# A change to a kernel

A Trainium2 kernel in raw Bass. Each change is traced through the code before it is run; then its result is given, and at the end why.

## The inputs

From the reference program:

~~~python
D_MODEL = 1024
BATCH = 1
SEQ = 256
DEPTH = 2
CHUNK = 64
Q_BLOCK = 128
SPARSE_Q_BLOCK = 64
D_MIX = D_MODEL
D_A = D_MIX // 2
D_B = D_MIX - D_A
HEAD_DIM = 64
A_HEADS = D_A // HEAD_DIM
B_HEADS = D_B // (2 * HEAD_DIM)
B_VDIM = 2 * HEAD_DIM
IDX_HEADS = 4
IDX_DIM = 64
TOPK_MAX = 256
ROPE_THETA = 500000.0
ROT_DIM = HEAD_DIM // 4
EPS = 1e-6
D_PLE = 256
NEG_INF = -1e30
D_IN = 3 * D_A + IDX_HEADS * IDX_DIM + IDX_DIM + IDX_HEADS + D_A + 4 * D_B
kernel_name = "hybrid_dsa_diffattn_sandwich_ple"
_drawn_inputs = setup_inputs
def setup_inputs(seed: int = 0) -> dict:
    key = jax.random.key(seed)
    ks = jax.random.split(key, 14)
    f32 = jnp.float32
    def nrm(k, shape, scale):
        return jax.random.normal(k, shape, f32) * scale
    return {
        "x": nrm(ks[0], (BATCH, SEQ, D_MODEL), 1.0),
        "p": nrm(ks[1], (DEPTH, BATCH, SEQ, D_PLE), 1.0),
        "pre_norm_g": 1.0 + nrm(ks[2], (DEPTH, D_MODEL), 0.02),
        "w_in": nrm(ks[3], (DEPTH, D_MODEL, D_IN), D_MODEL ** -0.5),
        "w_out": nrm(ks[4], (DEPTH, D_MIX, D_MODEL), D_MIX ** -0.5),
        "post_norm_g": 1.0 + nrm(ks[5], (DEPTH, D_MODEL), 0.02),
        "lambda_q1": nrm(ks[6], (DEPTH, HEAD_DIM), 0.1),
        "lambda_k1": nrm(ks[7], (DEPTH, HEAD_DIM), 0.1),
        "lambda_q2": nrm(ks[8], (DEPTH, HEAD_DIM), 0.1),
        "lambda_k2": nrm(ks[9], (DEPTH, HEAD_DIM), 0.1),
        "subln_g": 1.0 + nrm(ks[10], (DEPTH, B_VDIM), 0.02),
        "w_ple_gate": nrm(ks[11], (DEPTH, D_MODEL, D_MODEL), D_MODEL ** -0.5),
        "w_ple_proj": nrm(ks[12], (DEPTH, D_PLE, D_MODEL), D_PLE ** -0.5),
        "ple_norm_g": 1.0 + nrm(ks[13], (DEPTH, D_MODEL), 0.02),
    }
def setup_inputs(seed=0):
    import zlib
    import numpy as np
    out = dict(_drawn_inputs(seed))
    spreads = {}
    factors = {}
    for name, (base, spread) in spreads.items():
        noise = np.random.default_rng([zlib.crc32(name.encode()), seed]).standard_normal(out[name].shape)
        drawn = base * np.exp(spread * noise) if base else spread * noise
        out[name] = __import__('jax').numpy.asarray(drawn.astype(out[name].dtype))
    for name, factor in factors.items():
        out[name] = (out[name] * factor).astype(out[name].dtype)
    return out
~~~

## The kernel

This version passes the check below. Parts that the changes do not touch are left out, as marked.

~~~python
import math
from contextlib import ExitStack
import concourse.bass as bass
from concourse import mybir
DEPTH, SEQ, D_MODEL, D_PLE = 2, 256, 1024, 256
P = 128
NB = SEQ // P
KT = D_MODEL // P
HEAD = 64
CHUNK = 64
TOPK = min(256, SEQ // 4)
D_HALF = D_MODEL // 2
A_HEADS, B_HEADS, IDX_HEADS = 8, 4, 4
ROT = HEAD // 4
EPS = 1e-6
# ... lines 16 to 19 left out
N = 512
_sizes = [D_HALF, D_HALF, D_HALF, IDX_HEADS * HEAD, HEAD, IDX_HEADS, D_HALF, D_HALF, D_HALF, D_HALF, D_HALF]
_off = [sum(_sizes[:i]) for i in range(len(_sizes))]
COL = dict(QA=_off[0], KA=_off[1], VA=_off[2], IDX=_off[3], GA=_off[6], QB=_off[7], KB=_off[8], VB=_off[9],
           GB=_off[10])
KU = 2
IN_CHUNKS = ["IDX", "QB", "KB", "VB", "QA", "KA", "VA", "GA", "GB"]
UNITS = [("PLE", n, 0, KU, N) for n in range(2)]
# ... lines 28 to 31 left out
U = len(UNITS)
# ... lines 33 to 36 left out
UQ = KT // KU
B0_ORDER = [("PLE", 0), ("PLE", 1)] + [(c, 0) for c in IN_CHUNKS] + [("WO", 0), ("WO", 1), ("WG", 0), ("WG", 1)]
RAW_SLOTS, SLOTS = 5, 9
UE = KU * N
def layer_steps(L):
    out = []
    def mms(chunk, order, side):
        for i, (u, b) in enumerate(order):
            out.append(("mm", FIRST[chunk] + u, b))
# ... lines 46 to 96 stand in the diff
    last_use = {}
    for pos, (L, s) in enumerate(steps):
        if s[0] == "mm":
# ... lines 100 to 106 stand in the diff
    fp32, f32r, bf16 = mybir.dt.float32, mybir.dt.float32r, mybir.dt.bfloat16
    ALU, ACT, AX = mybir.AluOpType, mybir.ActivationFunctionType, mybir.AxisListType
    STEPS, SPLITS = all_steps()
    ctx = ExitStack()
    with ctx:
        def sb(name, shape, dt=fp32):
            return ctx.enter_context(nc.sbuf_tensor(name, shape, dt))
        def sem(name):
            return ctx.enter_context(nc.semaphore(name))
        raw = sb("raw", [P, RAW_SLOTS, UE])
        w_hi = sb("w_hi", [P, SLOTS, UE], f32r)
        w_lo = sb("w_lo", [P, SLOTS, UE], f32r)
        resid = sb("resid", [P, NB, D_MODEL])
        work = sb("work", [P, NB, D_MODEL])
        act_hi = sb("act_hi", [P, NB, KT, P], f32r)
        act_lo = sb("act_lo", [P, NB, KT, P], f32r)
        p_raw = sb("p_raw", [P, NB, D_PLE])
        p_hi = sb("p_hi", [P, NB, D_PLE // P, P], f32r)
        p_lo = sb("p_lo", [P, NB, D_PLE // P, P], f32r)
        emb = sb("emb", [P, NB, D_MODEL])
# ... lines 127 to 131 left out
        y_mix = [qT[g][:, :, :].rearrange("p j t -> p (j t)").rearrange("p (b n) -> p b n", b=NB) for g in range(2)]
        probs = sb("probs", [P, 4, N])
        pT = sb("pT", [P, 3, 4, P])
# ... lines 135 to 140 left out
        junk = sb("junk", [P, D_MODEL], bf16)
        g_pre = sb("g_pre", [P, D_MODEL])
        g_post = sb("g_post", [P, D_MODEL])
        g_ple = sb("g_ple", [P, D_MODEL])
        g_sub = sb("g_sub", [P, P])
        g_subs = sb("g_subs", [P, P])
        lam_in = sb("lam_in", [P, 4, HEAD])
        lam_prod = sb("lam_prod", [P, 2, HEAD])
# ... lines 149 to 156 stand in the diff
        top8 = sb("top8", [P, 8])
        neg_max = sb("neg_max", [P, 2, 4])
        row_sum = sb("row_sum", [P, 2, NB, 8])
        row_rec = sb("row_rec", [P, 2, NB, 8])
        mix_c = sb("mix_c", [P, 4])
        ssq = sb("ssq", [P, 3, NB, 2])
        var = sb("var", [P, 3, NB])
        rstd = sb("rstd", [P, 3, NB])
        ssq_h = sb("ssq_h", [P, NB, B_HEADS])
        var_h = sb("var_h", [P, NB, B_HEADS])
        rstd_h = sb("rstd_h", [P, NB, B_HEADS])
        scale_h = sb("scale_h", [P, NB, B_HEADS])
        minus_half = sb("minus_half", [P, B_HEADS])
        proj = [ctx.enter_context(nc.psum_tensor(f"proj{i}", [P, N], fp32)) for i in range(4)]
        sc = [ctx.enter_context(nc.psum_tensor(f"sc{i}", [P, N], fp32)) for i in range(2)]
        tr = ctx.enter_context(nc.psum_tensor("tr", [P, N], fp32))
        pv = ctx.enter_context(nc.psum_tensor("pv", [P, N], fp32))
        raw_in = [sem(f"raw_in{i}") for i in range(RAW_SLOTS)]
        hi_done, lo_done = sem("hi_done"), sem("lo_done")
# ... lines 176 to 183 stand in the diff
        rstd_done = [sem(f"rstd_done{i}") for i in range(3)]
        h_done, x1_done, x2_done = sem("h_done"), sem("x1_done"), sem("x2_done")
        t8_done, at_hi, at_lo = sem("t8_done"), sem("at_hi"), sem("at_lo")
        ptr_done, p_hi_done, p_lo_done = sem("ptr_done"), sem("p_hi_done"), sem("p_lo_done")
        ple_out = sem("ple_out")
        idx_out, z_out, v_out = sem("idx_out"), sem("z_out"), sem("v_out")
        rope_idx, rope_z = sem("rope_idx"), sem("rope_z")
        tr_done, tr_out = sem("tr_done"), sem("tr_out")
        dots_done, relu_done, score_done = sem("dots_done"), sem("relu_done"), sem("score_done")
        mask_done = sem("mask_done")
        s_done, max_done, exp_done, mix_done = (sem(n) for n in ("s_done", "max_done", "exp_done", "mix_done"))
        pv_done, pv_out = sem("pv_done"), sem("pv_out")
        sqh_done, varh_done, rstdh_done = sem("sqh_done"), sem("varh_done"), sem("rstdh_done")
        sig_done, glu_done, y_done = sem("sig_done"), sem("glu_done"), sem("y_done")
        wo_scaled, wg_sig, e_done = sem("wo_scaled"), sem("wg_sig"), sem("e_done")
        lam_sum, lam_exp, lam_done = sem("lam_sum"), sem("lam_exp"), sem("lam_done")
        dve_chain, pool_chain = sem("dve_chain"), sem("pool_chain")
        stored = sem("stored")
        def bank_of(chunk, n, b):
            if chunk == "PLE":
                return 2 * (1 - n) + b
            if chunk in ("WO", "WG"):
                return (2 if b == 0 else 0) + n
            return 2 * (IN_CHUNKS.index(chunk) % 2) + b
        def wait_sum(eng, L, chunk, n, b):
            if b == 0:
                eng.wait_ge(b0_done, L * len(B0_ORDER) + B0_ORDER.index((chunk, n)) + 1)
            else:
                eng.wait_ge(unit_used, L * U + LAST_OF[chunk, n] + 1)
        Z_ORDER = ["QB", "KB", "QA", "KA"]
# ... lines 214 to 216 left out
        tr_steps = [s for s in layer_steps(0) if s[0] in ("TI", "T", "PT")]
# ... lines 218 to 220 left out
        def s_task(i):
            g, r = divmod(i, 6)
            if r < 2:
                return g, 0, list(range(r, 8, 2)), P
            q, odd = divmod(r - 2, 2)
            return g, 1, [4 * q + odd, 4 * q + odd + 2], SEQ
        def pt_task(n):
            si = [0, 2, 4, 6, 7, 8, 9, 10, 11][n]
            g, b, maps, keys = s_task(si)
            return g, b, [(m // 2 if g == 0 else m, kt, si, j * keys + kt * P)
                          for j, m in enumerate(maps) for kt in range(b + 1)]
# ... lines 232 to 235 left out
        PV_GROUP = [(0, 0, [0]), (0, 1, [1, 2]), (1, 0, [3, 4]), (1, 1, [5, 6, 7, 8])]
        T8_BASE = dict(h=0, y=4, x=8)
        def t8_index(kind, b, half):
            return T8_BASE[kind] + 2 * b + half
# ... lines 240 to 247 stand in the diff
                if chunk == "PLE":
                    src = w_ple_proj[L, :, n * N:(n + 1) * N]
                elif chunk == "WO":
                    src = w_out[L, k0 * P:(k0 + nk) * P, n * N:(n + 1) * N]
                elif chunk == "WG":
                    src = w_ple_gate[L, k0 * P:(k0 + nk) * P, n * N:(n + 1) * N]
                else:
                    src = w_in[L, k0 * P:(k0 + nk) * P, COL[chunk]:COL[chunk] + cols]
                if g >= RAW_SLOTS:
# ... lines 257 to 266 stand in the diff
            def link(ins):
                chain[0] += 1
                ins.then_inc(pool_chain, 1)
                pool.wait_ge(pool_chain, chain[0])
# ... lines 271 to 290 stand in the diff
            nc.gpsimd.tensor_copy(ident16[:, :], ident[:, :]).then_inc(const_done, 1)
# ... lines 292 to 301 stand in the diff
                    pool.wait_ge(*rot_user[0])
                rot_user[0] = (done, value)
                lo_half, hi_half = view[:, :, 0:ROT // 2], view[:, :, ROT // 2:ROT]
                def table(t, cols):
                    return t[:, b:b + 1, cols].to_broadcast([P, heads, cols.stop - cols.start])
                nc.gpsimd.tensor_tensor(rot_a[:, 0:heads, :], view[:, :, 0:ROT], table(cos2, slice(0, ROT)), ALU.mult)
                nc.gpsimd.tensor_tensor(rot_b[:, 0:heads, 0:ROT // 2], hi_half, table(sin2, slice(0, ROT // 2)),
                                        ALU.mult)
                link(nc.gpsimd.tensor_tensor(rot_b[:, 0:heads, ROT // 2:ROT], lo_half,
                                             table(sin2, slice(ROT // 2, ROT)), ALU.mult))
                nc.gpsimd.tensor_tensor(view[:, :, 0:ROT], rot_a[:, 0:heads, :], rot_b[:, 0:heads, :],
                                        ALU.add).then_inc(done, 1)
            def inv_sqrt(i, L, b):
                pool.wait_ge(var_done[i], L * 2 + b + 1)
                nc.gpsimd.tensor_tensor(rstd[:, i, b:b + 1], var[:, i, b:b + 1], minus_half[:, 0:1],
                                        ALU.pow).then_inc(rstd_done[i], 1)
            for pos, (L, s) in enumerate(STEPS):
                kind = s[0]
                if kind == "mm":
                    chunk, n, k0, nk, cols = UNITS[s[1]]
# ... lines 322 to 324 left out
                    if chunk == "IDX":
                        pool.wait_ge(idx_out, L * 2 + b + 1)
                        rope_rows(z_idx[:, b, :].rearrange("p (h d) -> p h d", d=HEAD), 6, b, rope_idx,
                                  L * 2 + b + 1)
                    elif chunk in Z_ORDER:
# ... lines 330 to 361 stand in the diff
            def copy(dst, src, scale=1.0):
                return nc.scalar.activation(dst, src, ACT.Copy, scale=scale)
            junk_user = [None]
            def junk_free(sem_, value):
                if junk_user[0]:
                    act.wait_ge(*junk_user[0])
                junk_user[0] = (sem_, value)
            def square_resid(L, b):
# ... lines 370 to 375 stand in the diff
                    act.wait_ge(raw_in[g % RAW_SLOTS], 16 * (g // RAW_SLOTS + 1))
                    if g >= SLOTS:
                        act.wait_ge(unit_used, g - SLOTS + 1)
                    copy(w_hi[:, g % SLOTS, 0:nk * cols], raw[:, g % RAW_SLOTS, 0:nk * cols]).then_inc(hi_done, 1)
                kind = s[0]
                if kind == "mm":
                    chunk, n, k0, nk, cols = UNITS[s[1]]
                    b = s[2]
                    if s[1] != LAST_OF[chunk, n] or chunk in ("WO", "WG"):
                        continue
                    ps = proj[bank_of(chunk, n, b)]
# ... lines 387 to 393 stand in the diff
                        copy(z_idx[:, b, 0:nqk], ps[:, 0:nqk])
                        copy(z_idx[:, b, nqk:nqk + HEAD], ps[:, 4 * HEAD:nqk])
# ... lines 396 to 398 left out
                    elif chunk in ("VB", "VA"):
                        copy(v_all[:, b, int(chunk == "VA"), :], ps[:, :]).then_inc(v_out, 1)
                    else:
                        if chunk == "GB":
                            act.wait_ge(y_done, L * 4 + b + 1)
                        else:
                            if L > 0:
# ... lines 406 to 420 stand in the diff
                    act.wait_ge(t8_done, L * 12 + i + 1)
                    copy(act_hi[:, s[2], 4 * s[3]:4 * s[3] + 4, :].rearrange("p k t -> p (k t)"),
                         sc[s[3]][:, :]).then_inc(at_hi, 1)
                elif kind == "TI":
# ... lines 425 to 428 left out
                elif kind == "T":
# ... lines 430 to 440 left out
                elif kind == "S":
# ... lines 442 to 446 left out
                    elif i - 4 in PT_OF_S:
                        act.wait_ge(tr_done, tr_index(L, ("PT", PT_OF_S[i - 4])))
# ... lines 449 to 455 left out
                    last.then_inc(exp_done, 1)
                elif kind == "PT":
# ... lines 458 to 461 left out
                    copy(pT[:, n % 3, :, :].rearrange("p t q -> p (t q)"), tr[:, :]).then_inc(tr_out, 1)
                elif kind == "PV":
                    for g, b, members in PV_GROUP:
                        if g == 0 and s[1] == members[-1]:
                            act.wait_ge(pv_done, L * 9 + members[-1] + 1)
                            act.wait_ge(mix_done, L * 3 + (1 if b == 0 else 3))
                            junk_free(sqh_done, L * 2 + b + 1)
                            for h in range(B_HEADS):
                                last = nc.scalar.activation(junk[:, h * P:(h + 1) * P], pv[:, h * P:(h + 1) * P],
                                                            ACT.Square, scale=row_rec[:, 0, b, 2 * h:2 * h + 1],
# ... lines 472 to 495 stand in the diff
        def _(dve):
            chain = [0]
            def link(ins):
                chain[0] += 1
                ins.then_inc(dve_chain, 1)
                dve.wait_ge(dve_chain, chain[0])
            def lambda_of(L):
                lam_init = 0.8 - 0.6 * math.exp(-0.3 * L)
                dve.wait_ge(small_in, 16 * 5 * (L + 1))
                link(nc.vector.tensor_tensor(lam_prod[:, :, :], lam_in[:, 0:2, :], lam_in[:, 2:4, :], ALU.mult))
                nc.vector.tensor_reduce(lam_s[:, :], lam_prod[:, :, :], AX.X, ALU.add).then_inc(lam_sum, 1)
                nc.vector.tensor_scalar(g_subs[:, :], g_sub[:, :], 1.0 - lam_init, None, ALU.mult)
                dve.wait_ge(lam_exp, L + 1)
# ... lines 509 to 515 stand in the diff
                else:
                    nc.vector.tensor_scalar(var[:, i, b:b + 1], ssq[:, i, b, 0:1], EPS, None, ALU.add)\
                        .then_inc(var_done[i], 1)
            for pos, (L, s) in enumerate(STEPS):
                for g in SPLITS[pos]:
                    nk, cols = UNITS[g % U][3:]
                    dve.wait_ge(hi_done, g + 1)
                    nc.vector.tensor_tensor(w_lo[:, g % SLOTS, 0:nk * cols], raw[:, g % RAW_SLOTS, 0:nk * cols],
# ... lines 524 to 526 left out
                if kind == "mm":
                    chunk, n, k0, nk, cols = UNITS[s[1]]
# ... lines 529 to 531 left out
                    g = int(chunk == "GA")
                    i = L * 4 + (0 if g else 2) + b + 1
                    dve.wait_ge(sig_done, i)
                    nc.vector.tensor_tensor(gate[:, b, :], proj[bank_of(chunk, n, b)][:, :], gate[:, b, :], ALU.mult)\
                        .then_inc(glu_done, 1)
                    dve.wait_ge(glu_done, i)
                    dve.wait_ge(pv_out, L * 4 + 2 * g + b + 1)
# ... lines 539 to 554 stand in the diff
                    i = t8_index(s[1], s[2], s[3])
                    dve.wait_ge(at_hi, L * 12 + i + 1)
                    nc.vector.tensor_tensor(act_lo[:, s[2], 4 * s[3]:4 * s[3] + 4, :].rearrange("p k t -> p (k t)"),
# ... lines 558 to 565 stand in the diff
                        continue
                    keys = (b + 1) * P
                    dve.wait_ge(relu_done, L * 4 + s[1] + 1)
                    for h in range(IDX_HEADS):
                        r = probs[:, 2 * b + h % 2, (h // 2) * keys:(h // 2 + 1) * keys]
                        w = w_idx[:, b, h:h + 1]
                        if h == 0:
                            ins = nc.vector.tensor_scalar(score[b][:, :], r, w, None, ALU.mult)
                        else:
                            ins = nc.vector.scalar_tensor_tensor(score[b][:, :], r, w, score[b][:, :], ALU.mult,
# ... lines 576 to 578 left out
                    ins.then_inc(score_done, 1)
                elif kind == "topk":
                    b, r = s[1:]
                    keys = (b + 1) * P
# ... lines 583 to 587 left out
                    if r == TOPK // 8 - 1:
                        nc.vector.tensor_scalar(sel_mask[b][:, :], score[b][:, :], TAKEN, NEG, ALU.is_gt, ALU.mult)\
                            .then_inc(mask_done, 1)
                elif kind == "S":
                    i = s[1]
                    g, b, maps, keys = s_task(i)
                    dve.wait_ge(s_done, L * 12 + i + 1)
                    if L * 12 + i >= 2:
                        dve.wait_ge(exp_done, L * 12 + i - 1)
# ... lines 597 to 602 stand in the diff
                    if g == 0 and i % 2:
                        link(rec)
                        if L * 3 + i // 2:
                            dve.wait_ge(mix_done, L * 3 + i // 2)
                        for j, m in enumerate(maps):
                            ins = nc.vector.scalar_tensor_tensor(mix_c[:, j:j + 1], row_rec[:, 0, b, m:m + 1],
                                                                 neg_lam[:, :], row_sum[:, 0, b, m - 1:m], ALU.mult,
                                                                 ALU.mult)
                        link(ins)
                        for j in range(len(maps)):
                            p1 = probs[:, (i - 1) % 4, j * keys:(j + 1) * keys]
                            p2 = probs[:, i % 4, j * keys:(j + 1) * keys]
                            ins = nc.vector.scalar_tensor_tensor(p1, p2, mix_c[:, j:j + 1], p1, ALU.mult, ALU.add)
                        ins.then_inc(mix_done, 1)
                elif kind == "PV":
                    for gi, (g, b, members) in enumerate(PV_GROUP):
                        if s[1] != members[-1]:
                            continue
                        if g == 1:
                            dve.wait_ge(pv_done, L * 9 + members[-1] + 1)
                            nc.vector.tensor_tensor(
                                y_mix[1][:, b, :].rearrange("p (h d) -> p h d", d=HEAD),
# ... lines 625 to 647 stand in the diff
                        nc.vector.scalar_tensor_tensor(work[:, b, n * N:(n + 1) * N],
                                                       proj[bank_of("WO", n, b)][:, :], rstd[:, 1, b:b + 1],
                                                       g_post[:, n * N:(n + 1) * N], ALU.mult, ALU.mult)\
                            .then_inc(wo_scaled, 1)
                    dve.wait_ge(wo_scaled, L * 4 + 2 * b + 2)
# ... lines 653 to 670 stand in the diff
                prev = L - 1
                if chunk == "PLE":
                    if L > 0:
                        pe.wait_ge(wg_sig, prev * 4 + (1 if n == 0 else 3) + b)
                elif chunk == "IDX":
                    pe.wait_ge(ple_out, L * 4 + 2 + b + 1)
                elif chunk == "QB":
# ... lines 678 to 701 left out
            for pos, (L, s) in enumerate(STEPS):
                kind = s[0]
                if kind == "mm":
# ... lines 705 to 714 left out
                    else:
                        src = "y" if chunk == "WO" else "x" if chunk == "WG" else "h"
                        pe.wait_ge(at_lo, L * 12 + t8_index(src, b, k0 // 4) + 1)
                        src_hi, src_lo = act_hi, act_lo
                    for k in range(nk):
                        hi = w_hi[:, g % SLOTS, k * cols:(k + 1) * cols]
                        lo = w_lo[:, g % SLOTS, k * cols:(k + 1) * cols]
# ... lines 722 to 724 left out
                        last = nc.tensor.matmul(ps, src_lo[:, b, k0 + k, :], hi, start=False, stop=last_k)
                    if b == 1:
                        last.then_inc(unit_used, 1)
# ... lines 728 to 735 stand in the diff
                        for k in range(D_PLE // P):
                            j = b * 2 + k
                            last = nc.tensor.transpose(pv[:, j * P:(j + 1) * P], p_raw[:, b, k * P:(k + 1) * P],
                                                       ident[:, :])
                    last.then_inc(ptr_done, 1)
                elif kind == "t8":
                    src, b, half = s[1:]
                    i = t8_index(src, b, half)
# ... lines 744 to 762 left out
                    last.then_inc(t8_done, 1)
                elif kind == "TI":
# ... lines 765 to 770 left out
                    last.then_inc(tr_done, 1)
                elif kind == "T":
# ... lines 773 to 778 left out
                    last.then_inc(tr_done, 1)
                elif kind == "D":
# ... lines 781 to 783 left out
                    pe.wait_ge(tr_out, tr_index(L, ("TI", b)))
# ... lines 785 to 793 left out
                    last.then_inc(dots_done, 1)
                elif kind == "S":
                    i = s[1]
                    g, b, maps, keys = s_task(i)
                    pe.wait_ge(tr_out, tr_index(L, ("T", "KB" if g == 0 else "KA", b)))
# ... lines 799 to 813 left out
                    last.then_inc(s_done, 1)
                elif kind == "PT":
# ... lines 816 to 825 left out
                    last.then_inc(tr_done, 1)
                elif kind == "PV":
# ... lines 828 to 830 left out
                    pe.wait_ge(tr_out, tr_index(L, ("PT", n)))
# ... lines 832 to 834 left out
                    for gi, (_, _, members) in enumerate(PV_GROUP):
                        if gi and n == members[0]:
                            pe.wait_ge(pv_out, L * 4 + gi)
# ... lines 838 to 841 left out
                    last.then_inc(pv_done, 1)
_INS = ["x", "p", "pre_norm_g", "w_in", "w_out", "post_norm_g", "lambda_q1", "lambda_k1", "lambda_q2", "lambda_k2",
        "subln_g", "w_ple_gate", "w_ple_proj", "ple_norm_g"]
def kernel(**inputs):
# ... lines 846 to 851 left out
    for name in _INS:
        a = _np.ascontiguousarray(inputs[name])
        arrays[f"in_{name}_dram"] = a
        args.append(nc.dram_tensor(f"in_{name}_dram", a.shape, _mybir.dt.from_np(a.dtype), kind="ExternalInput").ap())
# ... lines 856 to 862 stand in the diff
    build(nc, *args)
    r = _run(nc, [arrays], core_ids=[0])
    return r.results[0]["out_0_dram"]
~~~

## The check

Each version is built for the chip and then run in the instruction-level simulator with its race detector on. The run must end, and the outputs must be finite and agree with the reference within bounds. A version can fail by a data race, a semaphore race, a deadlock, NaN or inf, wrong values, a read of memory that it has not written, or a refusal by the build. The simulator fills memory that was never written with NaN and refuses most reads of bytes that still belong to an earlier tile.

## Change 1, to the kernel above

~~~diff
--- before.py
+++ after.py
@@ -46,51 +46,42 @@
             out.extend(side.get(i, ()))
     both = [(u, b) for u in range(UQ) for b in range(NB)]
     one = lambda b, n=UQ: [(u, b) for u in range(n)]
+    ple = [(n, b) for n in range(2) for b in range(NB)]
+    t8 = lambda src, b: [("t8", src, b, 0), ("t8", src, b, 1)]
     if L == 0:
-        out += [("pT",), ("pre", 0), ("pre", 1)]
-        mms("PLE", [(n, b) for n in range(2) for b in range(NB)], {})
+        out += [("pT", 0), ("pre", 0, 0)]
+        mms("PLE", ple, {1: t8("h", 0), 3: [("pre", 1, 0)]})
+        mms("IDX", one(0), {})
     else:
-        mms("PLE", [(n, b) for n in range(2) for b in range(NB)],
-            {0: [("ple0", 1, L - 1)], 1: [("ple1", 1, L - 1)], 3: [("pre", 1)]})
-    out += [("t8", "h", 0, 0), ("t8", "h", 0, 1)]
-    mms("IDX", one(0), {})
-    mms("QB", one(0), {1: [("t8", "h", 1, 0), ("t8", "h", 1, 1)]})
+        mms("PLE", ple, {0: [("ple0", 1, 1, L - 1)] + t8("h", 0), 2: [("ple1", 1, L - 1)]})
+        mms("IDX", one(0), {0: [("pre", 1, L)]})
+    mms("QB", one(0), {1: t8("h", 1)})
     mms("IDX", one(1), {})
     mms("QB", one(1), {1: [("TI", 0)], 2: [("D", 0)], 3: [("D", 1)]})
-    kb = {i: [("topk", 0, i)] for i in range(8)}
-    kb[0] = [("TI", 1)] + kb[0]
-    kb[1] = [("T", "QB", 0)] + kb[1]
-    kb[2] = [("D", 2)] + kb[2]
-    kb[3] = [("D", 3)] + kb[3]
-    kb[4] = [("T", "QB", 1)] + kb[4]
-    mms("KB", both, kb)
-    vb = {i: [("topk", 1, i)] for i in range(8)}
-    vb[2] = [("T", "KB", 0)] + vb[2]
-    vb[3] = [("S", 0)] + vb[3]
-    vb[4] = [("T", "KB", 1), ("S", 1)] + vb[4]
-    vb[5] = [("S", 2)] + vb[5]
-    vb[6] = [("S", 3)] + vb[6]
-    vb[7] = [("PT", 0)] + vb[7]
-    mms("VB", both, vb)
-    mms("QA", both, {0: [("S", 4)], 1: [("S", 5)], 2: [("PV", 0)], 3: [("PT", 1)], 4: [("PV", 1)], 5: [("PT", 2)],
-                     6: [("PV", 2)]})
-    mms("KA", both, {2: [("T", "QA", 0)], 4: [("T", "QA", 1)]})
-    mms("VA", both, {2: [("T", "KA", 0)], 3: [("S", 6)], 4: [("T", "KA", 1), ("S", 7)], 5: [("S", 8), ("PT", 3)],
-                     6: [("S", 9), ("PT", 4)], 7: [("S", 10)]})
-    mms("GA", both, {0: [("PT", 5), ("S", 11)], 1: [("PV", 3), ("PT", 6)], 2: [("PV", 4), ("PT", 7)],
-                     3: [("PV", 5), ("PT", 8)], 4: [("PV", 6)], 5: [("PV", 7)], 6: [("PV", 8)]})
+    mms("KB", both, {0: [("TI", 1), ("topk", 0, 0)], 1: [("T", "QB", 0), ("topk", 0, 1)], 2: [("D", 2), ("topk", 0, 2)],
+                     3: [("D", 3)], 4: [("T", "QB", 1), ("topk", 0, 3)], 5: [("topk", 0, 4), ("lam",)],
+                     6: [("topk", 0, 5)], 7: [("topk", 0, 6)]})
+    mms("VB", both, {0: [("topk", 0, 7)], 1: [("topk", 1, 0)], 2: [("T", "KB", 0)], 3: [("S", 0)],
+                     4: [("T", "KB", 1), ("R", 0)], 5: [("S", 1)], 6: [("R", 1)], 7: [("S", 2), ("PT", 0)]})
+    mms("QA", both, {0: [("R", 2), ("topk", 1, 1)], 1: [("S", 3), ("PV", 0)], 2: [("hv", 0), ("R", 3)],
+                     3: [("S", 4), ("hn", 0)], 4: [("R", 4), ("PT", 1)], 5: [("S", 5)], 6: [("R", 5), ("PV", 1)],
+                     7: [("PT", 2), ("topk", 1, 2)]})
+    mms("KA", both, {0: [("topk", 1, 3)], 1: [("PV", 2)], 2: [("T", "QA", 0), ("hv", 1), ("topk", 1, 4)], 3: [("hn", 1)],
+                     4: [("T", "QA", 1)], 5: [("topk", 1, 5)], 6: [("topk", 1, 6)], 7: [("topk", 1, 7)]})
+    mms("VA", both, {2: [("T", "KA", 0)], 3: [("S", 6)], 4: [("T", "KA", 1), ("R", 6)], 5: [("S", 7), ("PT", 3)],
+                     6: [("S", 8), ("R", 7)], 7: [("S", 9), ("R", 8), ("PT", 4)]})
+    mms("GA", both, {0: [("S", 10), ("R", 9), ("PT", 5)], 1: [("PV", 3), ("PT", 6), ("R", 10)], 2: [("S", 11), ("PV", 4)],
+                     3: [("PV", 5), ("PT", 7), ("R", 11)], 4: [("PV", 6), ("PT", 8)], 5: [("PV", 7)], 6: [("PV", 8)]})
     mms("GB", one(0), {})
-    mms("GB", one(1), {1: [("t8", "y", 0, 0), ("t8", "y", 0, 1)]})
-    mms("WO", one(0, 2 * UQ), {4: [("t8", "y", 1, 0), ("t8", "y", 1, 1)]})
-    wo1 = {0: [("post0", 0)], 1: [("post1", 0)], 5: [("t8", "x", 0, 0), ("t8", "x", 0, 1)]}
-    if L + 1 < DEPTH:
-        wo1[2] = [("pT",)]
-    mms("WO", one(1, 2 * UQ), wo1)
-    mms("WG", one(0, 2 * UQ), {0: [("post0", 1)], 1: [("post1", 1)], 5: [("t8", "x", 1, 0), ("t8", "x", 1, 1)]})
-    mms("WG", one(1, 2 * UQ), {0: [("ple0", 0, L)], 2: [("ple1", 0, L)],
-                               4: [("pre", 0, L + 1)] if L + 1 < DEPTH else []})
+    mms("GB", one(1), {2: t8("y", 0)})
+    mms("WO", one(0, 2 * UQ), {4: t8("y", 1) + [("post0", 0, 0)]})
+    mms("WO", one(1, 2 * UQ), {0: [("post0", 0, 1)], 1: [("post1", 0)], 4: t8("x", 0) + [("post0", 1, 0)],
+                               5: [("pT", L + 1)] if L + 1 < DEPTH else []})
+    mms("WG", one(0, 2 * UQ), {0: [("post0", 1, 1)], 1: [("post1", 1)], 4: t8("x", 1) + [("ple0", 0, 0, L)]})
+    mms("WG", one(1, 2 * UQ), {0: [("ple0", 0, 1, L)], 1: [("ple1", 0, L)],
+                               3: [("pre", 0, L + 1)] if L + 1 < DEPTH else [], 4: [("ple0", 1, 0, L)]})
     if L + 1 == DEPTH:
-        out += [("ple0", 1, L), ("ple1", 1, L)]
+        out += [("ple0", 1, 1, L), ("ple1", 1, L)]
     return out
 def all_steps():
     steps = [(L, s) for L in range(DEPTH) for s in layer_steps(L)]
@@ -100,7 +91,7 @@
             last_use[L * U + s[1]] = pos
     splits = [[] for _ in steps]
     for g in range(DEPTH * U):
-        splits[0 if g < SLOTS else last_use[g - SLOTS] + 2].append(g)
+        splits[2 + g // 2 if g < SLOTS else last_use[g - SLOTS] + 2].append(g)
     return steps, splits
 def build(nc, x, p, pre_norm_g, w_in, w_out, post_norm_g, lambda_q1, lambda_k1, lambda_q2, lambda_k2, subln_g,
           w_ple_gate, w_ple_proj, ple_norm_g, rope, out):
@@ -149,8 +140,8 @@
         lam_s = sb("lam_s", [P, 2])
         lam_e = sb("lam_e", [P, 2])
         neg_lam = sb("neg_lam", [P, 1])
-        cos2 = sb("cos2", [P, NB, ROT])
-        sin2 = sb("sin2", [P, NB, ROT])
+        rot_tab = sb("rot_tab", [P, NB, 2 * ROT])
+        cos2, sin2 = rot_tab[:, :, 0:ROT], rot_tab[:, :, ROT:2 * ROT]
         rot_a = sb("rot_a", [P, 8, ROT])
         rot_b = sb("rot_b", [P, 8, ROT])
         w_idx = sb("w_idx", [P, NB, IDX_HEADS])
@@ -176,8 +167,9 @@
         unit_used = sem("unit_used")
         b0_done = sem("b0_done")
         x_in = [sem(f"x_in{b}") for b in range(NB)]
-        rope_in, p_in, gpre_in, gpost_in, gple_in, small_in = (
-            sem(n) for n in ("rope_in", "p_in", "gpre_in", "gpost_in", "gple_in", "small_in"))
+        p_in = [sem(f"p_in{L}") for L in range(DEPTH)]
+        gpre_in = [sem(f"gpre_in{L}") for L in range(DEPTH)]
+        rope_in, gpost_in, gple_in, small_in = (sem(n) for n in ("rope_in", "gpost_in", "gple_in", "small_in"))
         const_done = sem("const_done")
         sq_done = [sem(f"sq_done{i}") for i in range(3)]
         var_done = [sem(f"var_done{i}") for i in range(3)]
@@ -240,8 +232,7 @@
         block = ctx.enter_context(nc.Block())
         @block.sync
         def _(sp):
-            for b in range(NB):
-                sp.dma_start(resid[:, b, :], x[0, b * P:(b + 1) * P, :]).then_inc(x_in[b], 16)
+            sp.dma_start(p_raw[:, :, :], p[0, 0].rearrange("(b p) d -> p b d", p=P)).then_inc(p_in[0], 16)
             for g in range(DEPTH * U):
                 L, u = divmod(g, U)
                 chunk, n, k0, nk, cols = UNITS[u]
@@ -257,10 +248,12 @@
                     sp.wait_ge(lo_done, g - RAW_SLOTS + 1)
                 sp.dma_start(raw[:, g % RAW_SLOTS, 0:nk * cols].rearrange("p (k n) -> p k n", k=nk),
                              src.rearrange("(k p) n -> p k n", p=P)).then_inc(raw_in[g % RAW_SLOTS], 16)
-            for b in range(NB):
-                sp.wait_ge(x2_done, (DEPTH - 1) * 2 + b + 1)
-                sp.dma_start(out[0, b * P:(b + 1) * P, :], resid[:, b, :]).then_inc(stored, 16)
-            sp.wait_ge(stored, 32)
+            for i in range(2 * NB):
+                b, n = divmod(i, 2)
+                sp.wait_ge(x2_done, (DEPTH - 1) * 4 + i + 1)
+                sp.dma_start(out[0, b * P:(b + 1) * P, n * N:(n + 1) * N], resid[:, b, n * N:(n + 1) * N])\
+                    .then_inc(stored, 16)
+            sp.wait_ge(stored, 16 * 2 * NB)
         @block.gpsimd
         def _(pool):
             chain = [0]
@@ -271,20 +264,11 @@
             def bcast(vec):
                 return vec.partition_broadcast(P)
             def load_p(L):
-                for b in range(NB):
-                    pool.dma_start(p_raw[:, b, :], p[L, 0, b * P:(b + 1) * P, :]).then_inc(p_in, 16)
+                pool.dma_start(p_raw[:, :, :], p[L, 0].rearrange("(b p) d -> p b d", p=P)).then_inc(p_in[L], 16)
             def load_small(L):
                 for i, v in enumerate((lambda_q1, lambda_q2, lambda_k1, lambda_k2)):
                     pool.dma_start(lam_in[:, i, :], bcast(v[L, :])).then_inc(small_in, 16)
                 pool.dma_start(g_sub[:, :], bcast(subln_g[L, :])).then_inc(small_in, 16)
-            load_p(0)
-            pool.dma_start(g_pre[:, :], bcast(pre_norm_g[0, :])).then_inc(gpre_in, 16)
-            for b in range(NB):
-                for half in range(2):
-                    cols = slice(half * ROT // 2, (half + 1) * ROT // 2)
-                    rows = slice(b * P, (b + 1) * P)
-                    pool.dma_start(cos2[:, b, cols], rope[0, rows, :]).then_inc(rope_in, 16)
-                    pool.dma_start(sin2[:, b, cols], rope[1 + half, rows, :]).then_inc(rope_in, 16)
             link(nc.gpsimd.memset(ident[:, :], 0.0))
             link(nc.gpsimd.affine_select(out=ident[:, :], in_=ident[:, :], compare_op=ALU.not_equal, fill=1.0, base=0,
                                          pattern=[[-1, P]], channel_multiplier=1))
@@ -292,10 +276,11 @@
             link(nc.gpsimd.memset(causal[:, :], 0.0))
             nc.gpsimd.memset(causal[0:CHUNK, SEQ - CHUNK:SEQ], NEG).then_inc(const_done, 1)
             link(nc.gpsimd.memset(minus_half[:, :], -0.5))
+            pool.dma_start(rot_tab[:, :, :], rope.rearrange("(b p) r -> p b r", p=P)).then_inc(rope_in, 16)
             load_small(0)
             pool.dma_start(g_post[:, :], bcast(post_norm_g[0, :])).then_inc(gpost_in, 16)
             pool.dma_start(g_ple[:, :], bcast(ple_norm_g[0, :])).then_inc(gple_in, 16)
-            pool.wait_ge(rope_in, 16 * 8)
+            pool.wait_ge(rope_in, 16)
             rot_user = [None]
             def rope_rows(view, heads, b, done, value):
                 if rot_user[0]:
@@ -330,32 +315,29 @@
                         pool.wait_ge(z_out, L * 8 + Z_ORDER.index(chunk) * 2 + b + 1)
                         rope_rows(z_view(chunk, b).rearrange("p (h d) -> p h d", d=HEAD), 8, b, rope_z,
                                   L * 8 + Z_ORDER.index(chunk) * 2 + b + 1)
-                elif kind == "PV":
-                    for gi, (g, b, members) in enumerate(PV_GROUP):
-                        if g == 0 and s[1] == members[-1]:
-                            pool.wait_ge(varh_done, L * 2 + b + 1)
-                            nc.gpsimd.tensor_tensor(rstd_h[:, b, :], var_h[:, b, :], minus_half[:, :],
-                                                    ALU.pow).then_inc(rstdh_done, 1)
+                elif kind == "hv":
+                    b = s[1]
+                    pool.wait_ge(varh_done, L * 2 + b + 1)
+                    nc.gpsimd.tensor_tensor(rstd_h[:, b, :], var_h[:, b, :], minus_half[:, :], ALU.pow)\
+                        .then_inc(rstdh_done, 1)
                 elif kind == "pre":
-                    inv_sqrt(0, s[2] if len(s) > 2 else L, s[1])
-                elif kind == "post0":
+                    inv_sqrt(0, s[2], s[1])
+                elif kind == "post1":
                     inv_sqrt(1, L, s[1])
-                elif kind == "ple0":
+                elif kind == "ple1":
                     inv_sqrt(2, s[2], s[1])
-                elif kind == "pT":
-                    nxt = 1 if pos == 0 else L + 2
-                    if nxt < DEPTH:
-                        pool.wait_ge(ptr_done, nxt)
-                        load_p(nxt)
-                if kind == "t8" and s[1] == "h" and s[2:] == (1, 1) and L + 1 < DEPTH:
+                elif kind == "pT" and s[1] + 1 < DEPTH:
+                    pool.wait_ge(ptr_done, s[1] + 1)
+                    load_p(s[1] + 1)
+                if kind == "t8" and s[1:] == ("h", 1, 1) and L + 1 < DEPTH:
                     pool.wait_ge(h_done, L * 2 + 2)
-                    pool.dma_start(g_pre[:, :], bcast(pre_norm_g[L + 1, :])).then_inc(gpre_in, 16)
+                    pool.dma_start(g_pre[:, :], bcast(pre_norm_g[L + 1, :])).then_inc(gpre_in[L + 1], 16)
                 if kind == "post1" and s[1] == 1 and L + 1 < DEPTH:
                     pool.wait_ge(x1_done, L * 2 + 2)
                     pool.dma_start(g_post[:, :], bcast(post_norm_g[L + 1, :])).then_inc(gpost_in, 16)
                     load_small(L + 1)
                 if kind == "ple1" and s[1] == 1 and s[2] + 1 < DEPTH:
-                    pool.wait_ge(x2_done, s[2] * 2 + 2)
+                    pool.wait_ge(x2_done, s[2] * 4 + 4)
                     pool.dma_start(g_ple[:, :], bcast(ple_norm_g[s[2] + 1, :])).then_inc(gple_in, 16)
         @block.scalar
         def _(act):
@@ -370,6 +352,10 @@
                 junk_free(sq_done[0], L * 2 + b + 1)
                 nc.scalar.activation(junk[:, :], resid[:, b, :], ACT.Square, scale=D_MODEL ** -0.5,
                                      accum_out=ssq[:, 0, b, 0:1]).then_inc(sq_done[0], 1)
+            for b in range(NB):
+                act.dma_start(resid[:, b, :], x[0, b * P:(b + 1) * P, :]).then_inc(x_in[b], 16)
+                if b == 0:
+                    act.dma_start(g_pre[:, :], pre_norm_g[0, :].partition_broadcast(P)).then_inc(gpre_in[0], 16)
             for pos, (L, s) in enumerate(STEPS):
                 for g in SPLITS[pos]:
                     nk, cols = UNITS[g % U][3:]
@@ -387,7 +373,7 @@
                     wait_sum(act, L, chunk, n, b)
                     if chunk == "PLE":
                         if L > 0:
-                            act.wait_ge(e_done, (L - 1) * 2 + b + 1)
+                            act.wait_ge(e_done, (L - 1) * 4 + 2 * b + n + 1)
                         copy(emb[:, b, n * N:(n + 1) * N], ps[:, :]).then_inc(ple_out, 1)
                     elif chunk == "IDX":
                         nqk = 5 * HEAD
@@ -406,15 +392,15 @@
                                 act.wait_ge(y_done, (L - 1) * 4 + 2 + b + 1)
                         nc.scalar.activation(gate[:, b, :], ps[:, :], ACT.Sigmoid).then_inc(sig_done, 1)
                 elif kind == "pT":
-                    m = 0 if pos == 0 else L + 1
+                    m = s[1]
                     act.wait_ge(ptr_done, m + 1)
                     copy(p_hi[:, :, :, :].rearrange("p b k t -> p (b k t)"), pv[:, :]).then_inc(p_hi_done, 1)
                 elif kind == "pre":
-                    b, M = s[1], (s[2] if len(s) > 2 else L)
+                    b, M = s[1:]
                     if M == 0:
                         act.wait_ge(x_in[b], 16)
                     else:
-                        act.wait_ge(x2_done, (M - 1) * 2 + b + 1)
+                        act.wait_ge(x2_done, (M - 1) * 4 + 2 * b + 2)
                     square_resid(M, b)
                 elif kind == "t8":
                     i = t8_index(s[1], s[2], s[3])
@@ -472,24 +458,21 @@
                                                             accum_out=ssq_h[:, b, h:h + 1])
                             last.then_inc(sqh_done, 1)
                 elif kind == "post0":
-                    b = s[1]
-                    junk_free(sq_done[1], L * 2 + b + 1)
-                    for n in range(2):
-                        wait_sum(act, L, "WO", n, b)
-                        last = nc.scalar.activation(junk[:, n * N:(n + 1) * N], proj[bank_of("WO", n, b)][:, :],
-                                                    ACT.Square, scale=D_MODEL ** -0.5, accum_out=ssq[:, 1, b, n:n + 1])
-                    last.then_inc(sq_done[1], 1)
+                    b, n = s[1:]
+                    junk_free(sq_done[1], L * 4 + 2 * b + n + 1)
+                    wait_sum(act, L, "WO", n, b)
+                    nc.scalar.activation(junk[:, 0:N], proj[bank_of("WO", n, b)][:, :], ACT.Square,
+                                         scale=D_MODEL ** -0.5, accum_out=ssq[:, 1, b, n:n + 1]).then_inc(sq_done[1], 1)
                 elif kind == "ple0":
-                    b, M = s[1:]
-                    for n in range(2):
-                        wait_sum(act, M, "WG", n, b)
-                        nc.scalar.activation(work[:, b, n * N:(n + 1) * N], proj[bank_of("WG", n, b)][:, :],
-                                             ACT.Sigmoid).then_inc(wg_sig, 1)
-                    act.wait_ge(e_done, M * 2 + b + 1)
-                    junk_free(sq_done[2], M * 2 + b + 1)
-                    nc.scalar.activation(junk[:, :], work[:, b, :], ACT.Square, scale=D_MODEL ** -0.5,
-                                         accum_out=ssq[:, 2, b, 0:1]).then_inc(sq_done[2], 1)
-                if kind == "t8" and s[1] == "h" and s[2:] == (0, 1):
+                    b, n, M = s[1:]
+                    wait_sum(act, M, "WG", n, b)
+                    half = work[:, b, n * N:(n + 1) * N]
+                    nc.scalar.activation(half, proj[bank_of("WG", n, b)][:, :], ACT.Sigmoid).then_inc(wg_sig, 1)
+                    act.wait_ge(e_done, M * 4 + 2 * b + n + 1)
+                    junk_free(sq_done[2], M * 4 + 2 * b + n + 1)
+                    nc.scalar.activation(junk[:, 0:N], half, ACT.Square, scale=D_MODEL ** -0.5,
+                                         accum_out=ssq[:, 2, b, n:n + 1]).then_inc(sq_done[2], 1)
+                elif kind == "lam":
                     act.wait_ge(lam_sum, L + 1)
                     nc.scalar.activation(lam_e[:, :], lam_s[:, :], ACT.Exp).then_inc(lam_exp, 1)
         @block.vector
@@ -509,7 +492,7 @@
                 nc.vector.tensor_scalar(neg_lam[:, :], lam_e[:, 1:2], lam_e[:, 0:1], -lam_init, ALU.subtract, ALU.add)\
                     .then_inc(lam_done, 1)
             def add_eps(i, L, b, parts):
-                dve.wait_ge(sq_done[i], L * 2 + b + 1)
+                dve.wait_ge(sq_done[i], parts * (L * 2 + b + 1))
                 if parts == 2:
                     nc.vector.tensor_scalar(var[:, i, b:b + 1], ssq[:, i, b, 0:1], ssq[:, i, b, 1:2], EPS, ALU.add,
                                             ALU.add).then_inc(var_done[i], 1)
@@ -539,16 +522,16 @@
                     nc.vector.tensor_tensor(y_mix[g][:, b, :], y_mix[g][:, b, :], gate[:, b, :], ALU.mult)\
                         .then_inc(y_done, 1)
                 elif kind == "pT":
-                    m = 0 if pos == 0 else L + 1
+                    m = s[1]
                     dve.wait_ge(p_hi_done, m + 1)
                     nc.vector.tensor_tensor(p_lo[:, :, :, :].rearrange("p b k t -> p (b k t)"), pv[:, :],
                                             p_hi[:, :, :, :].rearrange("p b k t -> p (b k t)").bitcast(fp32),
                                             ALU.subtract).then_inc(p_lo_done, 1)
                 elif kind == "pre":
-                    b, M = s[1], (s[2] if len(s) > 2 else L)
+                    b, M = s[1:]
                     add_eps(0, M, b, 1)
                     dve.wait_ge(rstd_done[0], M * 2 + b + 1)
-                    dve.wait_ge(gpre_in, 16 * (M + 1))
+                    dve.wait_ge(gpre_in[M], 16)
                     nc.vector.scalar_tensor_tensor(work[:, b, :], resid[:, b, :], rstd[:, 0, b:b + 1], g_pre[:, :],
                                                    ALU.mult, ALU.mult).then_inc(h_done, 1)
                 elif kind == "t8":
@@ -558,8 +541,6 @@
                                             sc[s[3]][:, :],
                                             act_hi[:, s[2], 4 * s[3]:4 * s[3] + 4, :].rearrange("p k t -> p (k t)")
                                             .bitcast(fp32), ALU.subtract).then_inc(at_lo, 1)
-                    if s[1:] == ("h", 0, 1):
-                        lambda_of(L)
                 elif kind == "D":
                     b, odd = divmod(s[1], 2)
                     if not odd:
@@ -597,6 +578,9 @@
                     nc.vector.tensor_reduce(neg_max[:, i % 2, 0:len(maps)],
                                             sc[i % 2][:, :].rearrange("p (m k) -> p m k", k=keys), AX.X, ALU.max,
                                             negate=True).then_inc(max_done, 1)
+                elif kind == "R":
+                    i = s[1]
+                    g, b, maps, keys = s_task(i)
                     dve.wait_ge(exp_done, L * 12 + i + 1)
                     own = slice(maps[0], maps[-1] + 1, 2)
                     rec = nc.vector.reciprocal(row_rec[:, g, b, own], row_sum[:, g, b, own])
@@ -625,23 +609,27 @@
                                 pv[:, :].rearrange("p (h d) -> p h d", d=HEAD),
                                 row_rec[:, 1, b, :].unsqueeze(2).to_broadcast([P, 8, HEAD]), ALU.mult)\
                                 .then_inc(pv_out, 1)
-                        else:
-                            dve.wait_ge(sqh_done, L * 2 + b + 1)
-                            nc.vector.tensor_scalar(var_h[:, b, :], ssq_h[:, b, :], 1.0 / P, EPS, ALU.mult, ALU.add)\
-                                .then_inc(varh_done, 1)
-                            dve.wait_ge(rstdh_done, L * 2 + b + 1)
-                            link(nc.vector.tensor_tensor(scale_h[:, b, :], rstd_h[:, b, :],
-                                                         row_rec[:, 0, b, :].rearrange("p (h c) -> p h c", c=2)[:, :, 0],
-                                                         ALU.mult))
-                            for h in range(B_HEADS):
-                                ins = nc.vector.scalar_tensor_tensor(
-                                    y_mix[0][:, b, h * P:(h + 1) * P], pv[:, h * P:(h + 1) * P],
-                                    scale_h[:, b, h:h + 1], g_subs[:, :], ALU.mult, ALU.mult)
-                            ins.then_inc(pv_out, 1)
-                elif kind == "post0":
-                    add_eps(1, L, s[1], 2)
+                elif kind == "hv":
+                    b = s[1]
+                    dve.wait_ge(sqh_done, L * 2 + b + 1)
+                    nc.vector.tensor_scalar(var_h[:, b, :], ssq_h[:, b, :], 1.0 / P, EPS, ALU.mult, ALU.add)\
+                        .then_inc(varh_done, 1)
+                elif kind == "hn":
+                    b = s[1]
+                    dve.wait_ge(rstdh_done, L * 2 + b + 1)
+                    link(nc.vector.tensor_tensor(scale_h[:, b, :], rstd_h[:, b, :],
+                                                 row_rec[:, 0, b, :].rearrange("p (h c) -> p h c", c=2)[:, :, 0],
+                                                 ALU.mult))
+                    for h in range(B_HEADS):
+                        ins = nc.vector.scalar_tensor_tensor(
+                            y_mix[0][:, b, h * P:(h + 1) * P], pv[:, h * P:(h + 1) * P],
+                            scale_h[:, b, h:h + 1], g_subs[:, :], ALU.mult, ALU.mult)
+                    ins.then_inc(pv_out, 1)
+                elif kind == "lam":
+                    lambda_of(L)
                 elif kind == "post1":
                     b = s[1]
+                    add_eps(1, L, b, 2)
                     dve.wait_ge(rstd_done[1], L * 2 + b + 1)
                     dve.wait_ge(gpost_in, 16 * (L + 1))
                     for n in range(2):
@@ -653,18 +641,21 @@
                     nc.vector.tensor_tensor(resid[:, b, :], resid[:, b, :], work[:, b, :], ALU.add)\
                         .then_inc(x1_done, 1)
                 elif kind == "ple0":
-                    b, M = s[1:]
-                    dve.wait_ge(wg_sig, M * 4 + 2 * b + 2)
-                    nc.vector.tensor_tensor(work[:, b, :], work[:, b, :], emb[:, b, :], ALU.mult).then_inc(e_done, 1)
-                    add_eps(2, M, b, 1)
+                    b, n, M = s[1:]
+                    half = work[:, b, n * N:(n + 1) * N]
+                    dve.wait_ge(wg_sig, M * 4 + 2 * b + n + 1)
+                    nc.vector.tensor_tensor(half, half, emb[:, b, n * N:(n + 1) * N], ALU.mult).then_inc(e_done, 1)
                 elif kind == "ple1":
                     b, M = s[1:]
+                    add_eps(2, M, b, 2)
                     dve.wait_ge(rstd_done[2], M * 2 + b + 1)
                     dve.wait_ge(gple_in, 16 * (M + 1))
-                    link(nc.vector.scalar_tensor_tensor(work[:, b, :], work[:, b, :], rstd[:, 2, b:b + 1], g_ple[:, :],
-                                                        ALU.mult, ALU.mult))
-                    nc.vector.tensor_tensor(resid[:, b, :], resid[:, b, :], work[:, b, :], ALU.add)\
-                        .then_inc(x2_done, 1)
+                    for n in range(2):
+                        cols = slice(n * N, (n + 1) * N)
+                        link(nc.vector.scalar_tensor_tensor(work[:, b, cols], work[:, b, cols], rstd[:, 2, b:b + 1],
+                                                            g_ple[:, cols], ALU.mult, ALU.mult))
+                        nc.vector.tensor_tensor(resid[:, b, cols], resid[:, b, cols], work[:, b, cols], ALU.add)\
+                            .then_inc(x2_done, 1)
         @block.tensor
         def _(pe):
             def wait_bank(L, chunk, n, b):
@@ -728,8 +719,8 @@
                     elif last_k:
                         last.then_inc(b0_done, 1)
                 elif kind == "pT":
-                    m = 0 if pos == 0 else L + 1
-                    pe.wait_ge(p_in, 32 * (m + 1))
+                    m = s[1]
+                    pe.wait_ge(p_in[m], 16)
                     if m > 0:
                         pe.wait_ge(pv_out, m * 4)
                     for b in range(NB):
@@ -856,7 +847,7 @@
     f32 = _np.float32
     inv = f32(500000.0) ** (-_np.arange(0, ROT, 2, dtype=f32) / f32(ROT))
     angle = _np.arange(SEQ, dtype=f32)[:, None] * inv[None, :]
-    table = _np.stack([_np.cos(angle), -_np.sin(angle), _np.sin(angle)]).astype(f32)
+    table = _np.concatenate([_np.cos(angle), _np.cos(angle), -_np.sin(angle), _np.sin(angle)], axis=1).astype(f32)
     arrays["rope_dram"] = table
     args.append(nc.dram_tensor("rope_dram", table.shape, _mybir.dt.float32, kind="ExternalInput").ap())
     args.append(nc.dram_tensor("out_0_dram", (1, SEQ, D_MODEL), _mybir.dt.float32, kind="ExternalOutput").ap())
~~~

### Trace

1. Hunks in order.
- `layer_steps`: new step kinds `R`, `hv`, `hn`, `lam`; `post0`, `ple0` per half; `t8`, `pre`, `topk`, `S`, `PT`, `PV` moved.
- `all_steps`: the first nine splits go to position `2 + g // 2` instead of 0.
- Tables: `rot_tab` replaces `cos2` and `sin2`.
- Semaphores: `p_in`, `gpre_in` become lists per layer.
- sync: loads `p[0]` first; stores `out` in four pieces on `x2_done`.
- gpsimd: one `rope` load; `hv`, `post1`, `ple1` take the power steps.
- scalar: loads `x` and `g_pre`; `e_done`, `sq_done[1]`, `sq_done[2]`, `x2_done` count halves; `lam` moved.
- vector: `R` split off `S`; `hv`/`hn` split off `PV`; halves in `ple0`, `ple1`.
- tensor: `pe.wait_ge(p_in[m], 16)`. Host: the table becomes [256, 32].

2. Layer 0 positions under the new list: 0 `("pT",0)`, 1 `("pre",0,0)`, 2 mm PLE n=0 b=0, 3 mm PLE n=0 b=1, then the side entry of index 1 gives 4 `t8 h 0 0` and 5 `t8 h 0 1`, 6 mm PLE n=1 b=0, 7 mm PLE n=1 b=1, 8 `("pre",1,0)`. `UNITS` begins with the two PLE units, so g=0 is last used at position 3 and g=1 at 7.

3. Splits: `splits[2 + g // 2 if g < SLOTS else last_use[g - SLOTS] + 2].append(g)`, SLOTS 9. g=0,1 at 2; 2,3 at 3; 4,5 at 4; 6,7 at 5; g=8 at 2+4=6. g=9 goes to last_use[0]+2 = 5. g=10 goes to 9. So position 5 holds [6, 7, 9] and position 6 holds [8]: unit 9 is split before unit 8. The old rule put 0 to 8 all at 0, where no such inversion arose. Do the counting semaphores stand this order?

4. `hi_done` first. ACT copies 0 to 7, then 9, then 8. After g=9 the count is 9. DVE at g=9 runs `dve.wait_ge(hi_done, g + 1)`, which asks for 10, and so stalls until ACT copies g=8 at position 6. Is that a deadlock? ACT in between does the t8 of position 5, waiting `t8_done` 2. PE needs `h_done` from DVE's position 1 and the PLE matmuls of positions 2 and 3, whose unit 0 is split at position 2. PE's own t8 waits are left out; these are the first two uses of `sc[0]` and `sc[1]`, with DVE's subtract for half 0 at position 4 already passed. ACT's g=8 waits `raw_in[3]` at 32; SP's load of g=8 needs `lo_done` 4, given by units 0 to 3. ACT's g=9 needs `unit_used` 1 and raw slot 4's second load, which needs `lo_done` 5. All of those come from before the stall, so ACT reaches g=8, the count becomes 10, and DVE goes on. On the printed lines there is no cycle.

5. `lo_done` next. DVE finishes units 0 to 7 (count 8), then g=9 (count 9), then the t8 subtract of position 5, then g=8 at position 6 (count 10). SP reuses raw slots by `sp.wait_ge(lo_done, g - RAW_SLOTS + 1)`, RAW_SLOTS 5. For g=13 the slot is 13 % 5 = 3, whose tenant is g=8, and the wait is 13-5+1 = 9. The ninth increment comes from g=9, not from g=8.
DVE's split of g=8 reads `raw[:, g % RAW_SLOTS, ...]`, slot 3, after that increment. SP's earlier waits, g=10 to 12, need 6, 7 and 8, already met. So the DMA of g=13 into `raw[:, 3]` is released at count 9, while DVE still has the t8 subtract and then the read of slot 3 to do.

6. Does anything else order that DMA after the read? SP's queue holds only `lo_done` waits before weight loads, and it waits on no other engine there. ACT's read of slot 3 for g=8 is ordered, since DVE's g=9 waited for `hi_done` 10. DVE's read is not: its completion is only the tenth increment. The next wait, g=14 at 10, lies after the issue of g=13. The Trainium skill's SBUF page says DMA and engines use separate ports, so no port arbitration holds it off either. This is a write-after-read race on raw slot 3, present in every run. If the new bytes land first, `w_lo` of unit 8 is also wrong.

7. Remaining places, briefly.
- `y_mix[0]` aliases `qT[0]`. `hn 0` writes `y_mix[0][:,0,:]`, j 0 and 1 if `qT` is [P,4,SEQ], while S 4 and 5 are still due. Tasks 4 and 5 take maps 4, 6 and 5, 7, which fall in j 2 and 3 if pairs share a j; the score lines are left out. `R 3` has waited `exp_done` for task 3, covering tasks 2 and 3.
- Probs: S 5 rewrites slot 1, read by `R 1`; DVE's `max_done` for S 5 comes after R 1 in its order. S 4 has PT 0 before it, S 10 has PT 3, S 11 has PT 4.
- `pT` slots: PT 6 follows PV 3, PT 7 follows PV 4, PT 8 follows PV 5.
- `pv_out`: `hn 0` and `hn 1` come before PV 1 and PV 3, which wait for `L * 4 + 1` and `L * 4 + 2`.

8. Half counts. `sq_done` waits become `parts*(L*2+b+1)`: 2, 4, 6, 8 for parts=2, matching one increment per half. `e_done` order is (0,0),(0,1),(1,0),(1,1), and ACT's emb copy waits `4(L-1)+2b+n+1`; the last one, PLE n=1 b=1, follows `ple0 1 1`. `x2_done` for b is `4(M-1)+2b+2`, and the stores wait 5 to 8. `wg_sig` keeps its order, so the PLE bank waits hold. `gpre_in[1]` is loaded after `h_done` 2. `rot_tab` is filled by one load before `pool.wait_ge(rope_in, 16)`, with column order cos, cos, -sin, sin agreeing with the two slices. `g_subs` is written at `lam` in KB, before `hn` in QA.

9. Weighing. The semaphore arithmetic of these places closes as far as the lines are printed. What does not close is the inversion of units 8 and 9: the load of unit 13 is released by the wrong increment while DVE's read of raw slot 3 is still to come. It stands on any schedule and comes early, during PLE of layer 0, ahead of any comparison of values. The forecast is a data race reported between the sync queue's DMA and the vector engine's read.

Verdict before the run: it fails with a data race (chance of passing: 4 in 100).

### Result

The version failed with a data race.

~~~text
RaceCondition: Single-core race (core 0)
WRITE(raw) without proper synchronization with prior op READ(raw) which is DVE instruction #15, but this WRITE is only synchronized with DVE instructions through #13. The current op is SDMA packets on HWDGE queue of SP (qSPDynamicHW) engines 0,1,2,3,4,5,6,7,8,9,10,11,12,13,14,15 (#14 on engine 0).
Prior Instruction I-1313 : DVE TensorTensor wait:S[hi_done]>=9 out=[dt.float32r@w_lo_set+8192:[[9216, 128], [1, 1024]]] in=[dt.float32@raw_set+3072:[[5120, 128], [1, 1024]], dt.float32@w_hi_set+8192:[[9216, 128], [1, 1024]]] op=AluOpType.subtract  update:S[lo_done]++1
Current Instruction I-75 :  SP DMACopy wait:S[lo_done]>=9 out=[dt.float32@raw_set+3072:[[5120, 128], [512, 2], [1, 512]]] in=[dt.float32@in_w_in_dram_set+3397444:[[4420, 128], [565760, 2], [1, 512]]] queue=qSPDynamicHW mode=Copy oob_is_err=True cce_op=AluOpType.bypass single_packet=False ant_dge_precooked=True  update:S[raw_in3]+=16
~~~

## Trying a fix

Steps 3 and 5 of the trace found this fault. The prior DVE read with `hi_done`>=9 on `w_lo` is the split of unit 8; the current SP write with `lo_done`>=9 on `raw_in3` is unit 13's load. A repair can keep the split order ascending, which `max` supplies while retaining the new stagger.

~~~diff
--- before.py
+++ after.py
@@ -92,5 +92,5 @@
     splits = [[] for _ in steps]
     for g in range(DEPTH * U):
-        splits[2 + g // 2 if g < SLOTS else last_use[g - SLOTS] + 2].append(g)
+        splits[2 + g // 2 if g < SLOTS else max(2 + g // 2, last_use[g - SLOTS] + 2)].append(g)
     return steps, splits
 def build(nc, x, p, pre_norm_g, w_in, w_out, post_norm_g, lambda_q1, lambda_k1, lambda_q2, lambda_k2, subln_g,
~~~

Unit 9 moves to position 6, behind unit 8 in the same list; unit 10 stays at 9. The positions then never decrease, so the ninth `lo_done` increment is unit 8's and covers the read of slot 3. Unit 9 is needed only in QB, so the later split should not deadlock. The remaining risk is a second fault in the moved attention steps or half counts, whose waits partly lie in left-out lines; the printed counts close, so passing is likelier. Chance of passing: 82 in 100.

The patched version passed the check.

The run confirms the repair and that no second fault lay behind the race in the simulator; the patched version was not run on a chip. The patch cures the fault, since the ninth `lo_done` increment is now unit 8's. It gives up only unit 9's place at position 5, where DVE stalled for unit 8 anyway. Capping the first branch at position 5 would also keep the order, but no run tested that.

## Why change 1 failed

A counting wait covers a unit only if that unit's increment is among those that must have come before the count is reached. SP loads in order of `g`, and its wait for `g - RAW_SLOTS + 1` is meant to cover the split of unit `g - RAW_SLOTS`, but it counts splits and does not name units. Before the change all of units 0 to 8 sat at position 0, ahead of every other split. A chip is exposed too: the Trainium skill's SBUF page gives DMA and engines separate ports, so only the semaphore orders them. Whether the new bytes would land first there is not run.

The trace in hindsight. The forecast was right, and steps 3 and 5 decided it. Step 7 is false in one detail: `S 4` stands before `hn 0` in the list, and DVE's `S 4` has waited for its `s_done`, so only `S 5` is still due when `hn 0` writes. That slip does not touch the forecast. The stall that step 4 examined is real, but the run went past it as far as this race. Step 4 leaned on left-out PE t8 lines, which the run settled by getting past the stall. Step 7 leaned on left-out score lines and an assumed `qT` shape; the patched version keeps those step lists and semaphore counts and passed, which settles those doubts for the simulator. The trace named no second fault, and none showed.

To carry over. When a schedule change moves work that several engines count with one semaphore, list the new order of increments and check that each counted wait still names the unit whose buffer it frees, above all where two placement formulas meet.
